# A change to a kernel

A Trainium2 kernel in Tile. Each change is traced through the code before it is run; then its result is given, and at the end why.

## The reference

~~~python
import jax, jax.numpy as jnp
from jax import lax
import numpy as np
D_MODEL = 1024
BATCH = 1
SEQ = 2048
DEPTH = 1
GRID_W = 64
HEAD_DIM = 64
A_HEADS = D_MODEL // (2 * HEAD_DIM)
A_KV_HEADS = A_HEADS // 4
A_WINDOW = 128
A_BLOCK = 128
B_HEADS = D_MODEL // (2 * HEAD_DIM)
B_KH_MAX = 8
B_KW = 16
D_FF = 4 * D_MODEL
EPS = 1e-6
A_WIDTH = A_HEADS * HEAD_DIM
A_KV_WIDTH = A_KV_HEADS * HEAD_DIM
B_WIDTH = B_HEADS * HEAD_DIM
IN_WIDTH = A_WIDTH + 2 * A_KV_WIDTH + 3 * B_WIDTH + 2 * D_MODEL
kernel_name = "hybrid_window_gqa_natten_gated_encoder"
def rms_norm(x, g):
    xf = x.astype(jnp.float32)
    var = jnp.mean(xf * xf, axis=-1, keepdims=True)
    return (xf * lax.rsqrt(var + EPS)).astype(x.dtype) * g
def alibi_slopes(n):
    return 2.0 ** (-8.0 * jnp.arange(1, n + 1, dtype=jnp.float32) / n)
def windowed_gqa(q, k, v, sink):
    b, s, _, d = q.shape
    nb = s // A_BLOCK
    grp = A_HEADS // A_KV_HEADS
    qb = q.reshape(b, nb, A_BLOCK, A_KV_HEADS, grp, d)
    pad = ((0, 0), (A_BLOCK, A_BLOCK), (0, 0), (0, 0))
    kp = jnp.pad(k, pad)
    vp = jnp.pad(v, pad)
    slopes = alibi_slopes(A_HEADS).reshape(A_KV_HEADS, grp)
    sink_f = sink.astype(jnp.float32).reshape(A_KV_HEADS, grp)
    scale = d ** -0.5
    def block(i):
        qi = qb[:, i]
        ki = lax.dynamic_slice_in_dim(kp, i * A_BLOCK, 3 * A_BLOCK, axis=1)
        vi = lax.dynamic_slice_in_dim(vp, i * A_BLOCK, 3 * A_BLOCK, axis=1)
        q_pos = i * A_BLOCK + jnp.arange(A_BLOCK)
        k_pos = (i - 1) * A_BLOCK + jnp.arange(3 * A_BLOCK)
        dist = jnp.abs(q_pos[:, None] - k_pos[None, :])
        valid = (dist <= A_WINDOW) & (k_pos[None, :] >= 0) & (k_pos[None, :] < s)
        sc = jnp.einsum('bqkgd,bskd->bkgqs', qi, ki).astype(jnp.float32) * scale
        sc = sc - slopes[:, :, None, None] * dist.astype(jnp.float32)
        sc = jnp.where(valid, sc, -jnp.inf)
        sink_col = jnp.broadcast_to(sink_f[None, :, :, None, None], sc.shape[:-1] + (1,))
        p = jax.nn.softmax(jnp.concatenate([sc, sink_col], axis=-1), axis=-1)[..., :-1]
        return jnp.einsum('bkgqs,bskd->bqkgd', p.astype(v.dtype), vi)
    out = lax.map(block, jnp.arange(nb))
    return jnp.moveaxis(out, 0, 1).reshape(b, s, A_WIDTH)
def neighborhood_attn(q, k, v, rpb):
    b, s, h, d = q.shape
    rows = s // GRID_W
    kh = min(B_KH_MAX, rows)
    qg = q.reshape(b, rows, GRID_W, h, d)
    kg = k.reshape(b, rows, GRID_W, h, d)
    vg = v.reshape(b, rows, GRID_W, h, d)
    cols = jnp.arange(GRID_W)
    col_start = jnp.clip(cols - B_KW // 2, 0, GRID_W - B_KW)
    col_idx = col_start[:, None] + jnp.arange(B_KW)[None, :]
    dc = col_idx - cols[:, None] + (B_KW - 1)
    rpb_f = rpb.astype(jnp.float32)
    scale = d ** -0.5
    def row(r):
        r0 = jnp.clip(r - kh // 2, 0, rows - kh)
        kr = lax.dynamic_slice_in_dim(kg, r0, kh, axis=1)
        vr = lax.dynamic_slice_in_dim(vg, r0, kh, axis=1)
        kn = kr[:, :, col_idx]
        vn = vr[:, :, col_idx]
        qr = lax.dynamic_index_in_dim(qg, r, axis=1, keepdims=False)
        sc = jnp.einsum('bchd,brckhd->bhcrk', qr, kn).astype(jnp.float32) * scale
        dr = r0 + jnp.arange(kh) - r + (B_KH_MAX - 1)
        bias = rpb_f[:, dr[:, None, None], dc[None, :, :]]
        sc = sc + jnp.transpose(bias, (0, 2, 1, 3))[None]
        p = jax.nn.softmax(sc.reshape(b, h, GRID_W, kh * B_KW), axis=-1)
        p = p.reshape(b, h, GRID_W, kh, B_KW).astype(v.dtype)
        return jnp.einsum('bhcrk,brckhd->bchd', p, vn)
    out = lax.map(row, jnp.arange(rows))
    return jnp.moveaxis(out, 0, 1).reshape(b, s, B_WIDTH)
def setup_inputs(seed: int = 0) -> dict:
    key = jax.random.key(seed)
    ks = jax.random.split(key, 14)
    f32 = jnp.float32
    def nrm(k, shape, scale):
        return jax.random.normal(k, shape, f32) * scale
    return {
        "x": nrm(ks[0], (BATCH, SEQ, D_MODEL), 1.0),
        "norm_mix": 1.0 + nrm(ks[1], (DEPTH, D_MODEL), 0.02),
        "w_in": nrm(ks[2], (DEPTH, D_MODEL, IN_WIDTH), D_MODEL ** -0.5),
        "b_gate": nrm(ks[3], (DEPTH, 2 * D_MODEL), 0.01),
        "sink": nrm(ks[4], (DEPTH, A_HEADS), 0.5),
        "rpb": nrm(ks[5], (DEPTH, B_HEADS, 2 * B_KH_MAX - 1, 2 * B_KW - 1), 0.1),
        "w_proj_a": nrm(ks[6], (DEPTH, A_WIDTH, D_MODEL), A_WIDTH ** -0.5),
        "w_proj_b": nrm(ks[7], (DEPTH, B_WIDTH, D_MODEL), B_WIDTH ** -0.5),
        "w_out": nrm(ks[8], (DEPTH, D_MODEL, D_MODEL), D_MODEL ** -0.5),
        "norm_mlp": 1.0 + nrm(ks[9], (DEPTH, D_MODEL), 0.02),
        "w_up": nrm(ks[10], (DEPTH, D_MODEL, D_FF), D_MODEL ** -0.5),
        "w_down": nrm(ks[11], (DEPTH, D_FF, D_MODEL), D_FF ** -0.5),
        "norm_final": 1.0 + nrm(ks[12], (D_MODEL,), 0.02),
    }
def reference(x, norm_mix, w_in, b_gate, sink, rpb, w_proj_a, w_proj_b, w_out,
              norm_mlp, w_up, w_down, norm_final):
    b, s, _ = x.shape
    sizes = [A_WIDTH, A_KV_WIDTH, A_KV_WIDTH, B_WIDTH, B_WIDTH, B_WIDTH, D_MODEL, D_MODEL]
    offsets = [int(o) for o in np.cumsum(sizes)[:-1]]
    for l in range(DEPTH):
        h = rms_norm(x, norm_mix[l])
        z = h @ w_in[l]
        q_a, k_a, v_a, q_b, k_b, v_b, g_a, g_b = jnp.split(z, offsets, axis=-1)
        y_a = windowed_gqa(q_a.reshape(b, s, A_HEADS, HEAD_DIM),
                           k_a.reshape(b, s, A_KV_HEADS, HEAD_DIM),
                           v_a.reshape(b, s, A_KV_HEADS, HEAD_DIM), sink[l])
        y_b = neighborhood_attn(q_b.reshape(b, s, B_HEADS, HEAD_DIM),
                                k_b.reshape(b, s, B_HEADS, HEAD_DIM),
                                v_b.reshape(b, s, B_HEADS, HEAD_DIM), rpb[l])
        gates = jax.nn.sigmoid((jnp.concatenate([g_a, g_b], axis=-1) + b_gate[l])
                               .astype(jnp.float32)).astype(x.dtype)
        merged = (gates[..., :D_MODEL] * (y_a @ w_proj_a[l])
                  + gates[..., D_MODEL:] * (y_b @ w_proj_b[l]))
        x = x + merged @ w_out[l]
        h2 = rms_norm(x, norm_mlp[l])
        x = x + jnp.square(jax.nn.relu(h2 @ w_up[l])) @ w_down[l]
    return rms_norm(x, norm_final)
_drawn_inputs = setup_inputs
def setup_inputs(seed=0):
    import zlib
    import numpy as np
    out = dict(_drawn_inputs(seed))
    spreads = {}
    factors = {'norm_mix': 8.0,
     'b_gate': 39.19,
     'sink': 8.0,
     'rpb': 6.998,
     'norm_mlp': 9.203,
     'norm_final': 8.252}
    for name, (base, spread) in spreads.items():
        noise = np.random.default_rng([zlib.crc32(name.encode()), seed]).standard_normal(out[name].shape)
        drawn = base * np.exp(spread * noise) if base else spread * noise
        out[name] = __import__('jax').numpy.asarray(drawn.astype(out[name].dtype))
    for name, factor in factors.items():
        out[name] = (out[name] * factor).astype(out[name].dtype)
    return out
~~~

## The kernel

This version passes the check below. Parts that the changes do not touch are left out, as marked.

~~~python
# ... lines 1 to 4 stand in the diff
from concourse.masks import make_identity
from concourse._compat import with_exitstack
F32 = mybir.dt.float32
F32R = mybir.dt.float32r
AF = mybir.ActivationFunctionType
ALU = mybir.AluOpType
PSUM = bass.MemoryType.PSUM
DRAM = bass.MemoryType.DRAM
D = 1024
S = 2048
HD = 64
AH = 8
BH = 8
FF = 4096
EPS = 1e-6
P = 128
KC = D // P
NB = 4
BT = 512
ROWS = 32
GW = 64
NEG = -1.0e30
O_QA, O_KA, O_VA, O_QB, O_KB, O_VB, O_GA, O_GB = 0, 512, 640, 768, 1280, 1792, 2304, 3328
B_R0 = [0, 4, 12, 20]
B_NR = [12, 16, 16, 12]
B_C0 = [0, 8, 24, 40]
B_W = [24, 32, 32, 24]
B_USE = [(0, 1), (0, 2), (0, 2), (1, 2), (1, 2), (2, 2), (2, 2), (3, 1)]
T_ROWS = 26
T_RO = 12
T_COFF = [8, 8, 8, 15]
T_W = [24, 32, 32, 24]
JT = [0, 1, 1, 2]
IT = [0, 1, 1, 2]
def bias_layout():
    off, at = {}, 0
    start = []
    for j in (0, 1, 3):
        start.append(at)
        for i in (0, 1, 3):
            off[(JT[j], IT[i])] = at - start[-1]
            at += B_NR[i] * B_W[j]
        start.append(at)
    return off, start, at
def host_constants():
    import numpy as np
# ... lines 51 to 54 left out
    off, start, total = bias_layout()
    mb = np.zeros((128, total), np.float32)
    at = 0
    for j in (0, 1, 3):
        for i in (0, 1, 3):
# ... lines 60 to 62 left out
            kc = B_C0[j] + np.arange(B_W[j])
            rs = np.clip(r - 4, 0, ROWS - 8)
            cs = np.clip(c - 8, 0, GW - 16)
            okr = (kr[None] >= rs[:, None]) & (kr[None] < rs[:, None] + 8)
            okc = (kc[None] >= cs[:, None]) & (kc[None] < cs[:, None] + 16)
            ok = okr[:, None, :, None] & okc[None, :, None, :]
            n = B_NR[i] * B_W[j]
            mb[:, at : at + n] = np.where(ok.reshape(128, n), np.float32(0), np.float32(NEG))
            at += n
    return da, mb
@with_exitstack
def encoder_layer(ctx, tc, x, norm_mix, w_in, b_gate, sink, rpb, w_pa, w_pb, w_out,
                  norm_mlp, w_up, w_down, norm_final, dist_a, mask_b, out):
    nc = tc.nc
    V, A, G, PE, SY = nc.vector, nc.scalar, nc.gpsimd, nc.tensor, nc.sync
    def pool(name, side=None, space=None, stack=None):
        kw = {"reuse_waits": "tile"} if space is not DRAM else {}
        if side:
            kw["side"] = side
        if space:
            kw["space"] = space
        return (stack or ctx).enter_context(tc.tile_pool(name=name, bufs=1, **kw))
    cp = pool("cp", side="left")
    wp = pool("wp", side="right")
    dp = pool("dp", space=DRAM)
    pp = pool("pp", space=PSUM)
    n_ps = [0]
    def psum(tag, bufs):
        n_ps[0] += 1
        return pp.tile([P, 512], F32, tag=tag, bufs=bufs, name=f"{tag}_{n_ps[0]}")
    n_t = [0]
    def T(pl, shape, dt, tag, bufs):
        n_t[0] += 1
        return pl.tile(shape, dt, tag=tag, bufs=bufs, name=f"{tag}_{n_t[0]}")
    ident = cp.tile([P, P], F32, name="ident")
    make_identity(nc, ident)
    g_mix = cp.tile([P, KC], F32, name="g_mix")
# ... lines 100 to 107 stand in the diff
    def bcast(ap1d, n):
        return bass.AP(ap1d.tensor, ap1d.offset, [[0, P], [1, n]])
    qs_a = [dp.tile([2, P, S], F32, name=f"qs_a{t}") for t in range(4)]
    qs_b = [dp.tile([2, P, S], F32, name=f"qs_b{t}") for t in range(4)]
# ... lines 112 to 118 stand in the diff
    x2d = [dp.tile([BT, D], F32, name=f"x2d{b}") for b in range(NB)]
    tabs = [dp.tile([BH, T_ROWS * w], F32, name=f"tab{n}") for n, w in enumerate((24, 32, 24))]
    pending = []
    def put(dst, src):
        pending.append((dst, src))
    def flush(keep=0):
        while len(pending) > keep:
            A.dma_start(*pending.pop(0))
# ... lines 127 to 139 stand in the diff
        return w[:, c : c + n]
    def mm3(ps, lh, ll, rh, rl, first, last):
        PE.matmul(ps, lh, rh, start=first, stop=False)
        PE.matmul(ps, lh, rl, start=False, stop=False)
        PE.matmul(ps, ll, rh, start=False, stop=last)
    def feature_tile(ps, hl, pages):
        hi, lo = pages
# ... lines 147 to 179 stand in the diff
                                   op0=ALU.mult, op1=ALU.subtract)
    def pages_of(pl, tag, bufs):
        return ([T(pl, [P, 4, BT], F32R, tag, bufs) for _ in range(2)],
                [T(pl, [P, 4, BT], F32R, tag, bufs) for _ in range(2)])
    s_h1 = ExitStack()
    s_h0 = ExitStack()
    s_x = ExitStack()
# ... lines 187 to 207 stand in the diff
            feature_tile(ps, hl, hp[b])
            th = T(wp, [P, BT], F32, "z", 2)
            tl = T(pl, [P, BT], F32, "el", 2)
            if tiled:
                pv = ps.rearrange("p (r j c) -> p j r c", r=8, j=4)
                hv, lv, hr, lr = (flipped(t) for t in (th, tl, th.bitcast(F32R), tl.bitcast(F32R)))
                A.copy(hr, pv)
                V.tensor_tensor(out=lr, in0=pv, in1=hv, op=ALU.subtract)
            else:
                A.activation(th.bitcast(F32R), ps, AF.Copy, scale=scale)
                V.scalar_tensor_tensor(out=tl.bitcast(F32R), in0=ps, scalar=scale, in1=th,
                                       op0=ALU.mult, op1=ALU.subtract)
            flush()
            for e in range(2):
                for z, t in enumerate((th, tl)):
                    put(dst[e, z * 64 : z * 64 + 64, b * BT : (b + 1) * BT], t[e * 64 : e * 64 + 64, :])
            yield
    def v_tile(pl, col, dst):
        hl = slice_of([(cols(w_in[0], col), KC)])
        yield
        for b in range(NB):
            ps = psum("mm", 3)
            feature_tile(ps, hl, hp[b])
            vt = T(wp, [P, BT], F32, "z", 2)
            A.copy(vt, ps)
            p2 = psum("mm", 3)
            for t in range(4):
                PE.transpose(p2[:, t * P : (t + 1) * P], vt[:, t * P : (t + 1) * P], ident)
            flush()
            v2 = T(pl, [P, 4, 2, 2, 64], F32, "v2", 1)
            p2v = p2.rearrange("p (t e d) -> p t e d", t=4, e=2)
            A.copy(v2[:, :, :, 0].bitcast(F32R), p2v)
            V.tensor_tensor(out=v2[:, :, :, 1].bitcast(F32R), in0=p2v, in1=v2[:, :, :, 0], op=ALU.subtract)
            put(dst[b * BT : (b + 1) * BT].rearrange("(t p) e d -> p t (e d)", p=P),
# ... lines 242 to 248 stand in the diff
        if b + 1 < NB:
            make_h(b + 1)
        for f in first:
            next(f, None)
    for f in first:
        next(f, None)
    flush()
    s_x.close()
    s_a = ExitStack()
    ap_ = pool("ap", side="left", stack=s_a)
    rp = rpb[0]
    for n, (w, lo_rel) in enumerate(((24, -8), (32, -8), (24, -15))):
        tb = T(ap_, [BH, T_ROWS, w], F32, "v2", 1)
        G.memset(tb, 0.0)
        ncol = min(w, 15 - lo_rel + 1)
        first = 15 + lo_rel
        SY.dma_start(tb[:, T_RO - 7 : T_RO + 8, 0:ncol], rp[:, :, first : first + ncol])
        SY.dma_start(tabs[n], tb.rearrange("h r w -> h (r w)"))
    dist = T(ap_, [P, 384], F32, "dist", 1)
    SY.dma_start(dist, dist_a)
    bias_a = [None] * 2
    def make_bias_a(g):
        t = T(ap_, [P, 4, 384], F32, "biasa", 1)
# ... lines 272 to 277 stand in the diff
        n = hi - lo
        base = (i - 1) * P
        q = T(ap_, [P, 4, P], F32R, "qa", 2)
        for t in range(2):
            SY.dma_start(q[:, 2 * t : 2 * t + 2, :].bitcast(F32),
                         qs_a[2 * g + t][:, :, i * P : (i + 1) * P].rearrange("e p t -> p e t"))
        ka = T(ap_, [P, 2, 384], F32R, "ka", 2)
        SY.dma_start(ka[:, 0, lo:hi].bitcast(F32), ks_a[g, :, base + lo : base + hi])
        SY.dma_start(ka[0:64, 1, lo:hi].bitcast(F32), ks_a[g, 64:128, base + lo : base + hi])
        SY.dma_start(ka[64:128, 1, lo:hi].bitcast(F32), ks_a[g, 0:64, base + lo : base + hi])
        v = T(ap_, [P, 3, P], F32R, "va", 3)
        SY.dma_start(v[:, c0:c1, :].bitcast(F32),
                     vs_a[base + lo : base + hi, g, :].rearrange("(c p) d -> p c d", p=P))
        s = T(ap_, [P, 4, 384], F32, "sa", 3)
        st = T(ap_, [P, 5, 4], F32, "sta", 4)
        mx, nm, sm, es, ri = (st[:, k, :] for k in range(5))
        for h in range(4):
            ps = psum("s", 2)
            PE.matmul(ps[:, :n], q[:, h, :], ka[:, 0, lo:hi], start=True, stop=False)
            PE.matmul(ps[:, :n], q[:, h, :], ka[:, 1, lo:hi], start=False, stop=True)
            V.tensor_tensor_reduce(out=s[:, h, lo:hi], in0=ps[:, :n], in1=bias_a[g][:, h, lo:hi], scale=1.0,
                                   scalar=sink_t[:, 4 * g + h : 4 * g + h + 1], op0=ALU.add, op1=ALU.max,
                                   accum_out=mx[:, h : h + 1])
        V.tensor_scalar(nm, mx, -1.0, None, ALU.mult)
        V.tensor_tensor(out=es, in0=sink_t[:, 4 * g : 4 * g + 4], in1=nm, op=ALU.add)
        A.activation(es, es, AF.Exp)
        for h in range(4):
            A.activation(s[:, h, lo:hi], s[:, h, lo:hi], AF.Exp, bias=nm[:, h : h + 1], accum_out=sm[:, h : h + 1])
        V.tensor_tensor(out=sm, in0=sm, in1=es, op=ALU.add)
        V.reciprocal(ri, sm)
        for h in range(4):
            G.tensor_scalar(s[:, h, lo:hi], s[:, h, lo:hi], ri[:, h : h + 1], 1.0, ALU.mult, ALU.mult)
        yield
        po = psum("av", 1)
        for c in range(c0, c1):
            pt = psum("pt", 2)
            for h in range(4):
                PE.transpose(pt[:, h * P : (h + 1) * P], s[:, h, c * P : (c + 1) * P], ident)
            ph = T(ap_, [P, 512], F32R, "ph", 3)
            pl = T(ap_, [P, 512], F32R, "pl", 3)
# ... lines 318 to 324 stand in the diff
        flush()
        put(y_a[g].rearrange("(h d) t -> d h t", d=64)[:, :, i * P : (i + 1) * P],
            t.rearrange("d (h q) -> d h q", h=4))
    def chain(gens):
        now = None
        for g in gens:
            next(g)
            if now is not None:
# ... lines 333 to 367 stand in the diff
        for b in blocks:
            ps = psum("mm", 3)
            feature_tile(ps, hl, hp[b])
            z = T(wp, [P, BT], F32, "z", 2)
# ... lines 372 to 381 stand in the diff
    boff, bstart, btotal = bias_layout()
    masks = T(bp, [P, btotal], F32, "masks", 1)
    SY.dma_start(masks, mask_b)
    jstart = {0: bstart[0], 1: bstart[2], 2: bstart[4]}
    jlen = {0: bstart[1] - bstart[0], 1: bstart[3] - bstart[2], 2: bstart[5] - bstart[4]}
    def make_bias_b(h, jt):
        j = (0, 1, 3)[jt]
        w = B_W[j]
        t = T(bp, [P, 1280], F32, "biasb", 2)
        for i in (0, 1, 3):
            n = B_NR[i] * w
            o = boff[(jt, IT[i])]
            first = h * T_ROWS * w + (B_R0[i] - 8 * i - 7 + T_RO) * w + (B_C0[j] - 16 * j - 15 + T_COFF[j])
            src = bass.AP(tabs[jt].tensor, tabs[jt].offset + first, [[w, 8], [1, 16], [1, n]])
            SY.dma_start(t[:, o : o + n], src)
        G.tensor_tensor(out=t[:, : jlen[jt]], in0=t[:, : jlen[jt]],
                        in1=masks[:, jstart[jt] : jstart[jt] + jlen[jt]], op=ALU.add)
        return t
    def load_k(h):
        k = T(bp, [P, S], F32R, "kb", 2)
        SY.dma_start(k.bitcast(F32), ks_b[h // 2][h % 2])
        return k
    def attn_b(h, j, k, bias):
        e, t = h % 2, h // 2
        w, jt = B_W[j], JT[j]
        kp = 4 * w
        q = T(bp, [P, 2, 4, P], F32R, "qb", 3)
        qv = qs_b[t][e].rearrange("p (i j t) -> p i j t", i=4, j=4)[:, :, j, :]
        SY.dma_start(q[:, 0].bitcast(F32), qv)
        SY.dma_start(q[0:64, 1].bitcast(F32), qv[64:128])
# ... lines 412 to 421 stand in the diff
        s = []
        for i in range(4):
            n = B_NR[i] * w
            ps = psum("s", 2)
            for z in range(2):
                PE.matmul(ps[:, :n], q[:, z, i, :], kv[:, B_R0[i] : B_R0[i] + B_NR[i], B_C0[j] : B_C0[j] + w],
                          start=z == 0, stop=z == 1)
            o = boff[(jt, IT[i])]
            si = T(bp, [P, 512], F32, "sb", 10)
            V.tensor_tensor_reduce(out=si[:, :n], in0=ps[:, :n], in1=bias[:, o : o + n], scale=1.0, scalar=-3.0e38,
                                   op0=ALU.add, op1=ALU.max, accum_out=mx[:, i : i + 1])
            s.append(si)
        V.tensor_scalar(nm, mx, -1.0, None, ALU.mult)
        for i in range(4):
            n = B_NR[i] * w
            A.activation(s[i][:, :n], s[i][:, :n], AF.Exp, bias=nm[:, i : i + 1], accum_out=sm[:, i : i + 1])
        V.reciprocal(ri, sm)
        for i in range(4):
            n = B_NR[i] * w
            G.tensor_scalar(s[i][:, :n], s[i][:, :n], ri[:, i : i + 1], 1.0, ALU.mult, ALU.mult)
        yield
        flush()
        po = psum("av", 1)
        first = True
        for pair in range(4):
            pt = psum("pt", 2)
            at, pieces = 0, []
            for c in (2 * pair, 2 * pair + 1):
                i0, ni = B_USE[c]
                for i in range(i0, i0 + ni):
                    rr = (4 * c - B_R0[i]) * w
                    PE.transpose(pt[:kp, at + (i - i0) * P : at + (i - i0 + 1) * P], s[i][:, rr : rr + kp], ident)
                pieces.append((c, i0, ni, at))
                at += ni * P
            ph = T(bp, [P, 512], F32R, "phb", 3)
            pl = T(bp, [P, 512], F32R, "plb", 3)
            A.copy(ph[:kp, :at], pt[:kp, :at])
            V.tensor_tensor(out=pl[:kp, :at], in0=pt[:kp, :at], in1=ph[:kp, :at].bitcast(F32), op=ALU.subtract)
            if pair == 0:
# ... lines 461 to 470 stand in the diff
        put(y_b[t].rearrange("(e d) (i j t) -> e d i j t", e=2, i=4, j=4)[e, :, :, j, :],
            y.rearrange("d (i t) -> d i t", i=4))
    def all_b():
        for h in range(BH):
            k = load_k(h)
            for j in range(4):
                if j != 2:
                    bias = make_bias_b(h, JT[j])
                u = attn_b(h, j, k, bias)
                next(u)
                yield u
    def ahead_of(units, n):
        ready = []
        for u in units:
            ready.append(u)
            if len(ready) > n:
# ... lines 487 to 502 stand in the diff
    pwo = pool("pwo", side="left", stack=s_wo)
    wo = []
    def load_wo(n):
        raw = T(wp, [P, KC, P], F32, "raw", 2)
        rv = raw.rearrange("p k f -> p (k f)")
        SY.dma_start(rv, w_out[0][n * P : (n + 1) * P, :])
        hl = T(pwo, [P, 2, D], F32R, "wo", 8)
        A.copy(hl[:, 0], rv)
        V.tensor_tensor(out=hl[:, 1], in0=rv, in1=hl[:, 0].bitcast(F32), op=ALU.subtract)
        wo.append(hl)
# ... lines 513 to 534 stand in the diff
            hl = slice_of([(cols(w_pa[0], f * P), 4), (cols(w_pb[0], f * P), 4)])
            parts = []
            for n in range(2):
                ps = psum("mm" if n == 0 else "s", 3 if n == 0 else 2)
                for c in range(4):
                    mm3(ps, hl[:, 0, 4 * n + c, :], hl[:, 1, 4 * n + c, :], yh[n][:, c], yl[n][:, c], c == 0, c == 3)
                g = T(wp if n else p4, [P, BT], F32, "z", 2)
                SY.dma_start(g, zg[b][0][n, f * P : (f + 1) * P, :])
                A.activation(g, g, AF.Sigmoid, bias=bg[:, 8 * n + f : 8 * n + f + 1])
                V.tensor_tensor(out=g, in0=ps, in1=g, op=ALU.mult)
                parts.append(g)
            G.tensor_tensor(out=parts[0], in0=parts[0], in1=parts[1], op=ALU.add)
            A.copy(mh[:, f], parts[0])
            V.tensor_tensor(out=ml[:, f], in0=parts[0], in1=mh[:, f].bitcast(F32), op=ALU.subtract)
# ... lines 549 to 591 stand in the diff
    old = None
    for m in range(2):
        acc = []
        for grp in range(NG):
            last = grp == NG - 1
            ats, wds = [], []
            if last and m == 0:
                nxt = x2_tiles(mp, "xin", 8, 2)
                normalised(mp, nxt)
            for f in range(grp * GF, (grp + 1) * GF):
# ... lines 602 to 610 stand in the diff
                    r = T(wp, [P, BT], F32, "z", 2)
                    A.activation(r, ps, AF.Relu)
                    V.tensor_tensor(out=r, in0=r, in1=r, op=ALU.mult)
                    A.copy(at[:, 0, b * BT : (b + 1) * BT], r)
                    G.tensor_tensor(out=at[:, 1, b * BT : (b + 1) * BT], in0=r,
                                    in1=at[:, 0, b * BT : (b + 1) * BT].bitcast(F32), op=ALU.subtract)
                ats.append(at)
                wds.append(wd)
# ... lines 619 to 625 stand in the diff
                    if b == 3:
# ... lines 627 to 633 stand in the diff
                    for n in range(GF):
# ... lines 635 to 641 stand in the diff
        "norm_mlp", "w_up", "w_down", "norm_final"]
_OUTS = [((1, 2048, 1024), "float32")]
def kernel(**inputs):
    import numpy as _np
    import concourse.bacc as _bacc
    import concourse.tile as _tile
    from concourse import mybir as _mybir
    from concourse.bass_utils import run_bass_kernel_spmd as _run
    nc = _bacc.Bacc("TRN2", target_bir_lowering=False, num_devices=1, dynamic_dma_scratch_size=1024)
    arrays, args = {}, []
    named = [(n, _np.ascontiguousarray(inputs[n])) for n in _INS]
    named += list(zip(("dist_a", "mask_b"), host_constants()))
    for name, a in named:
        arrays[f"in_{name}_dram"] = a
        args.append(nc.dram_tensor(f"in_{name}_dram", a.shape, _mybir.dt.from_np(a.dtype), kind="ExternalInput").ap())
    for i, (shape, dtype) in enumerate(_OUTS):
        dt = _mybir.dt.from_np(_np.dtype(dtype))
        args.append(nc.dram_tensor(f"out_{i}_dram", shape, dt, kind="ExternalOutput").ap())
    with _tile.TileContext(nc, schedule_with_timeline_sim=True) as tc:
        encoder_layer(tc, *args)
    r = _run(nc, [arrays], core_ids=[0])
    got = tuple(r.results[0][f"out_{i}_dram"] for i in range(len(_OUTS)))
    return got[0]
~~~

## The check

Each version is built for the chip and then run in the instruction-level simulator with its race detector on. The run must end, and the outputs must be finite and agree with the reference within bounds. A version can fail by a data race, a semaphore race, a deadlock, NaN or inf, wrong values, a read of memory that it has not written, or a refusal by the build. The simulator fills memory that was never written with NaN and refuses most reads of bytes that still belong to an earlier tile. Tile gives a tile its slot at its first write; tiles of one tag take their slots in the order in which the code first writes them, while other ready work may be reordered; a deadlock over slots is found when the kernel is built.

## Change 1, to the kernel above

~~~diff
--- before.py
+++ after.py
@@ -1,4 +1,4 @@
-from contextlib import ExitStack
+from contextlib import ExitStack, nullcontext
 import concourse.bass as bass
 import concourse.tile as tile
 from concourse import mybir
@@ -100,8 +100,11 @@
     g_mlp = cp.tile([P, KC], F32, name="g_mlp")
     bg = cp.tile([P, 16], F32, name="bg")
     sink_t = cp.tile([P, AH], F32, name="sink_t")
-    half = cp.tile([P, 1], F32, name="half")
-    G.memset(half, -0.5)
+    power = cp.tile([P, 1], F32, name="power")
+    G.memset(power, -0.5)
+    warm = cp.tile([P, 1], F32, name="warm")
+    G.memset(warm, 1.0)
+    A.activation(warm, warm, AF.Square)
     def flipped(t):
         (step, n), _ = t.ap
         return bass.AP(t.tensor, t.offset + P - 1, [[step, n], [P, 4], [-16, 8], [-1, 16]])
@@ -112,7 +115,7 @@
     ks_a = dp.tile([2, P, S], F32, name="ks_a")
     ks_b = [dp.tile([2, P, S], F32, name=f"ks_b{t}") for t in range(4)]
     vs_a = dp.tile([S, 2, P], F32, name="vs_a")
-    vs_b = [dp.tile([S, 2, P], F32, name=f"vs_b{t}") for t in range(4)]
+    vs_b = dp.tile([S, BH, P], F32, name="vs_b")
     zg = [[dp.tile([2, D, BT], F32, name=f"zg{b}")] for b in range(NB)]
     y_a = [dp.tile([256, S], F32, name=f"y_a{g}") for g in range(2)]
     y_b = [dp.tile([P, S], F32, name=f"y_b{t}") for t in range(4)]
@@ -127,13 +130,13 @@
     def split_weights(raw, hl):
         A.copy(hl[:, 0], raw)
         G.tensor_tensor(out=hl[:, 1], in0=raw, in1=hl[:, 0].bitcast(F32), op=ALU.subtract)
-    def slice_of(parts):
+    def slice_of(parts, pl=wp):
         raw = T(wp, [P, KC, P], F32, "raw", 2)
         at = 0
         for ap, n in parts:
             SY.dma_start(raw[:, at : at + n, :], ap.rearrange("(k p) f -> p k f", p=P))
             at += n
-        hl = T(wp, [P, 2, KC, P], F32R, "whl", 2)
+        hl = T(pl, [P, 2, KC, P], F32R, "whl", 2 if pl is wp else 1)
         split_weights(raw, hl)
         return hl
     def cols(w, c, n=P):
@@ -147,33 +150,29 @@
         for k in range(KC):
             mm3(ps, hl[:, 0, k, :], hl[:, 1, k, :], hi[k // 4][:, k % 4, :], lo[k // 4][:, k % 4, :],
                 k == 0, k == KC - 1)
+    last_dma = [None]
     def load_tile(pl, tag, bufs, rows):
-        halves = []
+        t = T(pl, [P, D], F32, tag, bufs)
+        last_dma[0] = SY.dma_start(t, rows).ins
+        return t
+    def rstd_of(pl, t):
+        st = T(pl, [P, 4], F32, "st", 4)
+        junk = T(pl, [P, 512], F32, "junk", 1)
         for n in range(2):
-            t = T(pl, [P, BT], F32, tag, bufs)
-            SY.dma_start(t, rows[:, n * BT : (n + 1) * BT])
-            halves.append(t)
-        return halves
-    def rstd_of(pl, halves):
-        st = T(pl, [P, 4], F32, "st", 4)
-        for n, t in enumerate(halves):
-            junk = T(pl, [P, BT], F32, "junk", 1)
-            A.activation(junk, t, AF.Square, accum_out=st[:, n : n + 1])
-        G.tensor_tensor(out=st[:, 2:3], in0=st[:, 0:1], in1=st[:, 1:2], op=ALU.add)
-        G.tensor_scalar(st[:, 2:3], st[:, 2:3], 1.0 / D, EPS, ALU.mult, ALU.add)
-        G.tensor_tensor(out=st[:, 3:4], in0=st[:, 2:3], in1=half, op=ALU.pow)
-        return st[:, 3:4]
+            A.activation(junk, t[:, n * 512 : (n + 1) * 512], AF.Square, accum_out=st[:, n : n + 1])
+        r = st[:, 2 : 3]
+        V.scalar_tensor_tensor(out=r, in0=st[:, 0:1], scalar=D * EPS, in1=st[:, 1:2], op0=ALU.add, op1=ALU.add)
+        G.tensor_tensor(out=r, in0=r, in1=power, op=ALU.pow)
+        return r
     def normalised(pl, tiles):
-        for halves in tiles:
-            r = rstd_of(pl, halves)
-            for t in halves:
-                V.tensor_scalar(t, t, r, None, ALU.mult)
-    def transposed(tiles, gain, pages, tag, bufs):
+        for t in tiles:
+            V.tensor_scalar(t, t, rstd_of(pl, t), float(D) ** 0.5, ALU.mult, ALU.mult)
+    def transposed(tiles, gain, pages, banks):
         hi, lo = pages
         for k in range(KC):
-            ps = psum(tag, bufs)
+            ps = psum(*banks[k % len(banks)])
             for t in range(4):
-                PE.transpose(ps[:, t * P : (t + 1) * P], tiles[t][k // 4][:, (k % 4) * P : (k % 4 + 1) * P], ident)
+                PE.transpose(ps[:, t * P : (t + 1) * P], tiles[t][:, k * P : (k + 1) * P], ident)
             h, l = hi[k // 4][:, k % 4, :], lo[k // 4][:, k % 4, :]
             A.activation(h, ps, AF.Copy, scale=gain[:, k : k + 1])
             V.scalar_tensor_tensor(out=l, in0=ps, scalar=gain[:, k : k + 1], in1=h.bitcast(F32),
@@ -187,21 +186,22 @@
     h1 = pool("h1", side="left", stack=s_h1)
     h0 = pool("h0", side="left", stack=s_h0)
     xp = pool("xp", side="left", stack=s_x)
-    with nc.allow_non_contiguous_dma(reason="small per-feature vectors"):
-        A.dma_start(g_mix, norm_mix[0].rearrange("(k p) -> p k", p=P))
-        A.dma_start(g_mlp, norm_mlp[0].rearrange("(k p) -> p k", p=P))
-        A.dma_start(bg, b_gate[0].rearrange("(k p) -> p k", p=P))
-    A.dma_start(sink_t, bcast(sink[0], AH))
     xf = x[0]
     hp = []
     def make_h(b):
         pg = pages_of(h1 if b else h0, "hT", 12 if b else 4)
-        tiles = [load_tile(xp, "xin", 16, xf[b * BT + t * P : b * BT + (t + 1) * P]) for t in range(4)]
+        tiles = [load_tile(xp, "xin", 8, xf[b * BT + t * P : b * BT + (t + 1) * P]) for t in range(4)]
+        if b == 0:
+            with tc.issue_after(last_dma[0]), nc.allow_non_contiguous_dma(reason="small per-feature vectors"):
+                SY.dma_start(g_mix, norm_mix[0].rearrange("(k p) -> p k", p=P))
+                SY.dma_start(g_mlp, norm_mlp[0].rearrange("(k p) -> p k", p=P))
+                SY.dma_start(bg, b_gate[0].rearrange("(k p) -> p k", p=P))
+                SY.dma_start(sink_t, bcast(sink[0], AH))
         normalised(xp, tiles)
-        transposed(tiles, g_mix, pg, "pt", 2)
+        transposed(tiles, g_mix, pg, (("pt", 2), ("s", 2), ("pt", 2), ("s", 2), ("av", 1)))
         hp.append(pg)
-    def qk_tile(pl, col, dst, scale, tiled=False):
-        hl = slice_of([(cols(w_in[0], col), KC)])
+    def qk_tile(pl, col, dst, scale, tiled=False, whl=wp):
+        hl = slice_of([(cols(w_in[0], col), KC)], whl)
         yield
         for b in range(NB):
             ps = psum("mm", 3)
@@ -242,7 +242,7 @@
                 v2.rearrange("p t e z d -> p t (e z d)"))
             yield
     make_h(0)
-    first = [qk_tile(xp, O_KA, ks_a, 1.0), v_tile(xp, O_VA, vs_a)]
+    first = [qk_tile(xp, O_KA, ks_a, 1.0), v_tile(xp, O_VA, vs_a), qk_tile(xp, O_QA, qs_a[0], 0.125, whl=xp)]
     for f in first:
         next(f)
     for b in range(NB):
@@ -272,6 +272,7 @@
         for h in range(4):
             G.tensor_scalar(t[:, h], dist, 2.0 ** -(4 * g + h + 1), 1.0, ALU.mult, ALU.mult)
         bias_a[g] = t
+    done = []
     def attn_a(g, i):
         c0, c1 = (1 if i == 0 else 0), (2 if i == 15 else 3)
         lo, hi = c0 * P, c1 * P
@@ -318,7 +319,8 @@
             A.copy(ph, pt)
             V.tensor_tensor(out=pl, in0=pt, in1=ph.bitcast(F32), op=ALU.subtract)
             PE.matmul(po, v[:, c, :], ph, start=c == c0, stop=False)
-            PE.matmul(po, v[:, c, :], pl, start=False, stop=c == c1 - 1)
+            last = PE.matmul(po, v[:, c, :], pl, start=False, stop=c == c1 - 1).ins
+        done.append(last)
         t = T(ap_, [64, 512], F32, "ya", 2)
         A.copy(t, po[64:128, :])
         V.tensor_tensor(out=t, in0=po[0:64, :], in1=t, op=ALU.add)
@@ -333,35 +335,42 @@
                 yield from now
             now = g
         yield from now
-    def drive(units, filler, share, ahead=1):
+    def drive(units, ahead=1):
         live = []
-        for n, u in enumerate(units):
+        for u in units:
             next(u)
             live.append(u)
             if len(live) > ahead:
                 next(live.pop(0), None)
-            for _ in range(share(n)):
-                next(filler, None)
         for u in live:
             next(u, None)
+    def paced(filler, total, rest, lag):
+        for n in range(total):
+            at = n * 32 // (total - rest) - lag if n < total - rest else 31
+            with tc.issue_after(done[at]) if at >= 0 else nullcontext():
+                next(filler, None)
+        for _ in filler:
+            pass
+        del done[:]
     def all_a():
         for g in range(2):
             make_bias_a(g)
             for i in range(16):
                 yield attn_a(g, i)
     flush()
-    for _ in chain([qk_tile(ap_, O_QA, qs_a[0], 0.125), qk_tile(ap_, O_QA + P, qs_a[1], 0.125)]):
+    for _ in chain([qk_tile(ap_, O_QA + P, qs_a[1], 0.125)]):
         pass
     flush()
     dense = [qk_tile(ap_, O_QA + 2 * P, qs_a[2], 0.125), qk_tile(ap_, O_QA + 3 * P, qs_a[3], 0.125)]
     for t in range(4):
         dense.append(qk_tile(ap_, O_QB + t * P, qs_b[t], 1.0, tiled=True))
         dense.append(qk_tile(ap_, O_KB + t * P, ks_b[t], 0.125))
-        dense.append(v_tile(ap_, O_VB + t * P, vs_b[t]))
     fill = chain(dense)
-    drive(all_a(), fill, lambda n: 2 if n % 4 != 3 else 1)
-    for _ in fill:
-        pass
+    drive(all_a())
+    last_a = done[-1]
+    paced(fill, 36, 0, 5)
+    flush()
+    s_a.close()
     def gate_tile(f, blocks):
         hl = slice_of([(cols(w_in[0], O_GA + f * P), KC)])
         yield
@@ -372,10 +381,33 @@
             A.copy(z, ps)
             A.dma_start(zg[b][0][f // 8, (f % 8) * P : (f % 8 + 1) * P, :], z)
             yield
-    for _ in chain(gate_tile(f, (0,)) for f in range(16)):
+    gates_0 = chain(gate_tile(f, (0,)) for f in range(16))
+    s_v = ExitStack()
+    vp = pool("vp", side="left", stack=s_v)
+    with tc.issue_after(last_a):
+        for _ in range(4):
+            next(gates_0)
+    hl = T(vp, [P, 2, KC, BT], F32R, "whl", 1)
+    for half in range(2):
+        raw = T(vp, [P, 4, BT], F32, "raw", 2)
+        SY.dma_start(raw, w_in[0][half * BT : half * BT + BT, O_VB : O_VB + BT].rearrange("(k p) f -> p k f", p=P))
+        split_weights(raw, hl[:, :, 4 * half : 4 * half + 4])
+    for tok in range(0, S, P):
+        ps = psum("mm", 3)
+        hi, lo = hp[tok // BT]
+        at = slice(tok % BT, tok % BT + P)
+        for k in range(KC):
+            mm3(ps, hi[k // 4][:, k % 4, at], lo[k // 4][:, k % 4, at], hl[:, 0, k, :], hl[:, 1, k, :], k == 0, k == KC - 1)
+        v2 = T(vp, [P, BH, 2, 64], F32, "v2", 2)
+        pv = ps.rearrange("p (e d) -> p e d", e=BH)
+        A.copy(v2[:, :, 0].bitcast(F32R), pv)
+        V.tensor_tensor(out=v2[:, :, 1].bitcast(F32R), in0=pv, in1=v2[:, :, 0], op=ALU.subtract)
+        flush()
+        put(vs_b[tok : tok + P], v2.rearrange("p e z d -> p e (z d)"))
+    flush()
+    s_v.close()
+    for _ in gates_0:
         pass
-    flush()
-    s_a.close()
     s_h0.close()
     s_b = ExitStack()
     bp = pool("bp", side="left", stack=s_b)
@@ -412,10 +444,10 @@
         SY.dma_start(q[64:128, 1].bitcast(F32), qv[0:64])
         yield
         v = T(bp, [P, 8, P], F32R, "vb", 2)
-        vsrc = vs_b[t].rearrange("(c r w) e d -> c r w e d", r=4, w=GW)
+        vsrc = vs_b.rearrange("(c r w) e d -> c r w e d", r=4, w=GW)
         for r in range(4):
             SY.dma_start(v[r * w : (r + 1) * w].bitcast(F32),
-                         vsrc[:, r, B_C0[j] : B_C0[j] + w, e, :].rearrange("c w d -> w c d"))
+                         vsrc[:, r, B_C0[j] : B_C0[j] + w, h, :].rearrange("c w d -> w c d"))
         st = T(bp, [P, 4, 4], F32, "stb", 4)
         mx, nm, sm, ri = (st[:, n, :] for n in range(4))
         kv = k.rearrange("p (r c) -> p r c", c=GW)
@@ -461,10 +493,11 @@
                 pieces.reverse()
             for c, i0, ni, o in pieces:
                 for z, src in enumerate((ph, pl)):
-                    PE.matmul(po[:, i0 * P : (i0 + ni) * P], v[:kp, c, :],
+                    last = PE.matmul(po[:, i0 * P : (i0 + ni) * P], v[:kp, c, :],
                               src[:kp, o : o + ni * P], start=first, stop=(c == 7 and z == 1),
-                              skip_group_check=True)
+                              skip_group_check=True).ins
                     first = False
+        done.append(last)
         y = T(bp, [64, BT], F32, "yb", 2)
         A.copy(y, po[64:128, :])
         V.tensor_tensor(out=y, in0=po[0:64, :], in1=y, op=ALU.add)
@@ -487,16 +520,32 @@
                 yield ready.pop(0)
         yield from ready
     fill = chain(gate_tile(f, (1, 2, 3)) for f in range(16))
-    for _ in range(2):
-        next(fill)
-    drive(ahead_of(all_b(), 1), fill, lambda n: 2 if n % 3 == 0 else 1)
+    drive(ahead_of(all_b(), 1))
     flush()
     s_b.close()
     pg_r = pool("pg_r", side="right")
     s_4 = ExitStack()
     p4 = pool("p4", side="right", stack=s_4)
-    for _ in fill:
-        pass
+    def load_y(b):
+        yh, yl = [], []
+        for n in range(2):
+            h = T(pg_r, [P, 4, BT], F32R, "page", 4)
+            l = T(pg_r, [P, 4, BT], F32R, "page", 4)
+            for c in range(4):
+                raw = T(p4, [P, BT], F32, "yraw", 2)
+                src = (y_a[c // 2][(c % 2) * P : (c % 2 + 1) * P] if n == 0 else y_b[c])[:, b * BT : (b + 1) * BT]
+                SY.dma_start(raw, src)
+                hc, lc = h[:, c], l[:, c]
+                if n == 1:
+                    raw = flipped(raw)
+                    hc, lc = (t.rearrange("p (r j c) -> p j r c", r=8, j=4) for t in (hc, lc))
+                A.copy(hc, raw)
+                V.tensor_tensor(out=lc, in0=raw, in1=hc.bitcast(F32), op=ALU.subtract)
+            yh.append(h)
+            yl.append(l)
+        return yh, yl
+    first_y = load_y(0)
+    paced(fill, 48, 6, 4)
     s_h1.close()
     h2e = pool("h2e", side="left")
     s_wo = ExitStack()
@@ -513,22 +562,7 @@
     def x2_tiles(pl, tag, bufs, b):
         return [load_tile(pl, tag, bufs, x2d[b][t * P : (t + 1) * P]) for t in range(4)]
     for b in range(NB):
-        yh, yl = [], []
-        for n in range(2):
-            h = T(pg_r, [P, 4, BT], F32R, "page", 4)
-            l = T(pg_r, [P, 4, BT], F32R, "page", 4)
-            for c in range(4):
-                raw = T(p4, [P, BT], F32, "yraw", 2)
-                src = (y_a[c // 2][(c % 2) * P : (c % 2 + 1) * P] if n == 0 else y_b[c])[:, b * BT : (b + 1) * BT]
-                SY.dma_start(raw, src)
-                hc, lc = h[:, c], l[:, c]
-                if n == 1:
-                    raw = flipped(raw)
-                    hc, lc = (t.rearrange("p (r j c) -> p j r c", r=8, j=4) for t in (hc, lc))
-                A.copy(hc, raw)
-                V.tensor_tensor(out=lc, in0=raw, in1=hc.bitcast(F32), op=ALU.subtract)
-            yh.append(h)
-            yl.append(l)
+        yh, yl = first_y if b == 0 else load_y(b)
         mh = T(p4, [P, KC, BT], F32R, "mh", 1)
         ml = T(p4, [P, KC, BT], F32R, "ml", 1)
         for f in range(8):
@@ -549,43 +583,45 @@
             if b == 0:
                 load_wo(f)
         if b == NB - 1:
-            tiles = x2_tiles(p4, "xr", 10, 1)
+            tiles = x2_tiles(p4, "xr", 5, 1)
             normalised(p4, tiles)
             h2_second = pages_of(pg_r, "page", 4)
-            transposed(tiles, g_mlp, h2_second, "av", 1)
+            transposed(tiles, g_mlp, h2_second, (("av", 1),))
         tiles = []
         for t in range(4):
             row0 = b * BT + t * P
-            halves = load_tile(p4, "xr", 10, xf[row0 : row0 + P])
+            xt = load_tile(p4, "xr", 5, xf[row0 : row0 + P])
             for c in range(2):
-                xt = halves[c]
+                xc = xt[:, c * BT : (c + 1) * BT]
                 ps = psum("pt", 2)
                 for k in range(KC):
                     mm3(ps, mh[:, k, t * P : (t + 1) * P], ml[:, k, t * P : (t + 1) * P],
                         wo[k][:, 0, c * BT : (c + 1) * BT], wo[k][:, 1, c * BT : (c + 1) * BT], k == 0, k == KC - 1)
-                V.tensor_tensor(out=xt, in0=ps, in1=xt, op=ALU.add)
-                flush()
-                put(x2d[b][t * P : (t + 1) * P, c * BT : (c + 1) * BT], xt)
-            tiles.append(halves)
+                V.tensor_tensor(out=xc, in0=ps, in1=xc, op=ALU.add)
+            flush()
+            put(x2d[b][t * P : (t + 1) * P], xt)
+            tiles.append(xt)
         if b == 0:
             h2_first = pages_of(h2e, "h2e", 4)
             flush()
             normalised(p4, tiles)
-            transposed(tiles, g_mlp, h2_first, "av", 1)
+            transposed(tiles, g_mlp, h2_first, (("av", 1),))
     flush()
     s_4.close()
     s_wo.close()
     mp = pool("mp", side="left")
     gf = mp.tile([P, D], F32, name="gf")
     SY.dma_start(gf, bcast(norm_final, D))
+    G.tensor_scalar(gf, gf, float(D) ** 0.5, 1.0, ALU.mult, ALU.mult)
     def finish(m, acc):
         for t in range(8):
             r = rstd_of(mp, acc[t])
+            row0 = (8 * m + t) * P
             for c in range(2):
-                V.scalar_tensor_tensor(out=acc[t][c], in0=acc[t][c], scalar=r,
+                half = acc[t][:, c * BT : (c + 1) * BT]
+                V.scalar_tensor_tensor(out=half, in0=half, scalar=r,
                                        in1=gf[:, c * BT : (c + 1) * BT], op0=ALU.mult, op1=ALU.mult)
-                row0 = (8 * m + t) * P
-                SY.dma_start(out[0, row0 : row0 + P, c * BT : (c + 1) * BT], acc[t][c])
+                SY.dma_start(out[0, row0 : row0 + P, c * BT : (c + 1) * BT], half)
     GF = 2
     NG = FF // P // GF
     pages = [h2_first, h2_second]
@@ -602,9 +638,9 @@
                 hl = slice_of([(cols(w_up[0], f * P), KC)])
                 raw = T(mp, [P, D], F32, "rawd", 2)
                 SY.dma_start(raw, w_down[0][f * P : (f + 1) * P, :])
-                wd = T(mp, [P, 2, D], F32R, "wd", 4)
+                wd = T(mp, [P, 2, D], F32R, "wd", 3)
                 split_weights(raw, wd)
-                at = T(mp, [P, 2, 2 * BT], F32R, "at", 4)
+                at = T(mp, [P, 2, 2 * BT], F32R, "at", 3)
                 for b in range(2):
                     ps = psum("mm", 3)
                     feature_tile(ps, hl, pages[b])
@@ -619,7 +655,7 @@
             if grp == 0:
                 if old is not None:
                     finish(0, old)
-                acc = x2_tiles(mp, "acc", 17, 2 * m) + x2_tiles(mp, "acc", 17, 2 * m + 1)
+                acc = x2_tiles(mp, "acc", 8, 2 * m) + x2_tiles(mp, "acc", 8, 2 * m + 1)
             if last and m == 0:
                 pages = []
                 for b in (2, 3):
@@ -627,7 +663,7 @@
                         nxt = x2_tiles(mp, "xin", 8, 3)
                         normalised(mp, nxt)
                     pages.append(pages_of(h2e, "h2e", 4) if b == 2 else pages_of(pg_r, "page", 4))
-                    transposed(nxt, g_mlp, pages[-1], "av", 1)
+                    transposed(nxt, g_mlp, pages[-1], (("mm", 3),))
             for t in range(8):
                 for c in range(2):
                     ps = psum("s" if c else "pt", 2)
@@ -635,7 +671,8 @@
                         mm3(ps, ats[n][:, 0, t * P : (t + 1) * P], ats[n][:, 1, t * P : (t + 1) * P],
                             wds[n][:, 0, c * BT : (c + 1) * BT], wds[n][:, 1, c * BT : (c + 1) * BT],
                             n == 0, n == GF - 1)
-                    V.tensor_tensor(out=acc[t][c], in0=ps, in1=acc[t][c], op=ALU.add)
+                    half = acc[t][:, c * BT : (c + 1) * BT]
+                    V.tensor_tensor(out=half, in0=ps, in1=half, op=ALU.add)
         old = acc
     finish(1, acc)
 _INS = ["x", "norm_mix", "w_in", "b_gate", "sink", "rpb", "w_proj_a", "w_proj_b", "w_out",
~~~

### Trace

1. The diff, hunk by hunk.
- Imports: `nullcontext`.
- Constants: `half` becomes `power`; a `warm` [P,1] tile gets a Square activation.
- `vs_b`: four DRAM tiles become one [S, BH, P].
- `slice_of` takes a pool; its `whl` has one buffer outside `wp`.
- `load_tile` gives one [P, D] tile and records the DMA; `rstd_of`, `normalised` and `transposed` are rewritten, with several PSUM tags.
- `make_h`: the small loads move to SY behind the x loads; `xin` 8.
- `first` gains the `qs_a[0]` tile.
- `attn_a` records its last matmul in `done`.
- `drive` loses filler and share; `paced` is new.
- Phase A: the eager chain shrinks to `qs_a[1]`; `v_tile` leaves `dense`; `drive(all_a())` stands before `paced(fill, 36, 0, 5)`; `s_a` closes earlier.
- Block 0 gates straddle a new `vp` stage that makes `vs_b`.
- `attn_b`: new `vs_b` indexing, `done`.
- Phase B: `drive`, then `load_y(0)`, then `paced(fill, 48, 6, 4)`.
- Tail: `xr` 5, `acc` 8, `wd` and `at` 3, gain folded into `gf`.

2. Norm arithmetic. The new r is (s0 + D·EPS + s1)^-0.5, which is (mean + EPS)^-0.5 / sqrt(D). `normalised` multiplies by `float(D) ** 0.5`, restoring it. `finish` multiplies by `gf`, scaled by `G.tensor_scalar(gf, gf, float(D) ** 0.5, 1.0, ...)`. Operands are SBUF only, so GpSimd is legal. `power` and `warm` are memset before they are read. The values agree.

3. Are the small vectors written before use? `g_mix`, `bg` and `sink_t` are loaded inside `make_h(0)`, before `transposed(tiles, g_mix, ...)`. `last_dma[0]` is an SY instruction, and the loads are on SY too, so the NoSync edge points backwards on that queue. No cycle follows.

4. PSUM tags in `transposed`: ("pt",2), ("s",2), ("av",1), ("mm",3) keep their buffer counts, 2+2+1+3 = 8 banks. Eight transposes in `make_h` take indices k % 5, and each tile is evacuated by A and V before its slot returns.

5. `first` in the x stage. Each generator loads weights on the first `next`, then one block per `make_h`. `qk_tile(xp, O_QA, qs_a[0], 0.125, whl=xp)` has its own `whl` of 8 KiB in `xp`, so the two `wp` slots serve the other two. Four blocks and a last `next` finish each, so `qs_a[0]` is complete after the final `flush()`.

6. Phase A, by source order. Which q tiles does the attention read?
`SY.dma_start(q[:, 2 * t : 2 * t + 2, :].bitcast(F32), qs_a[2 * g + t]...)`.
For g = 0 these are `qs_a[0]` and `qs_a[1]`; for g = 1, `qs_a[2]` and `qs_a[3]`.
Writers: `qs_a[0]` in step 5; `qs_a[1]` in `chain([qk_tile(ap_, O_QA + P, qs_a[1], 0.125)])` and the `flush()` after it. `qs_a[2]` and `qs_a[3]` are the first two entries of `dense`, which only becomes the generator `fill`. Building a generator emits nothing.

7. Running `drive(all_a())`. The new loop takes each u from `units`, calls `next(u)`, and never touches a filler.
- Unit 0: g = 0, i = 0, reads `qs_a[0]` and `qs_a[1]` columns 0..127: written.
- Unit 15: g = 0, i = 15, the same tiles: written.
- Unit 16: g = 1, i = 0, reads `qs_a[2]` and `qs_a[3]` columns 0..127. At this point no `next(fill)` has run, so no `put` into either tile has been traced.
- Unit 31 reads columns 1920..2047 of the same two tiles, still with no writer.
Only afterwards does `paced(fill, 36, 0, 5)` trace `qk_tile(... qs_a[2] ...)`.

8. Could something order the writes first anyway? In the old code the filler advanced two blocks per unit for n % 4 != 3, seven per four units: 28 blocks by unit 16, beyond the eight for `qs_a[2]` and `qs_a[3]`. That advance has gone with the `share` loop. Tile derives dependences from the order of accesses as traced, so a write traced after a read becomes a write-after-read edge: the put waits for the read. `tc.issue_after(done[at])` only adds NoSync edges that hold filler work behind attention matmuls: n = 0 gives at = -5, no edge; n = 6 gives 6·32//36 - 5 = 0. Reordering of ready work cannot place the write ahead of a read it must follow. So all 16 units of g = 1 read DRAM that nothing has written.

9. `ks_a` and `vs_a` are written in `first`, and `y_a` later by `put`, so the q load is the only broken source in this phase. The q bytes arriving are the NaN fill in simulation, if the access is not refused outright; they would go on to `PE.matmul(ps[:, :n], q[:, h, :], ...)`.

10. Remaining places. `fill` yields 10 tiles × 4 = 40 blocks; the paced 36 plus the trailing `for _ in filler` consume all, and `done` has 32 entries with at ≤ 35·32//36 - 5 = 26. `last_a = done[-1]` is taken before `del done[:]`. Phase B: 48 blocks, at = n·32//42 - 4 up to 27, then 31 for the last six; 32 units exist.

11. The `vp` stage: matmul stationary h pages [128 × 128 tokens], moving weights 512 wide, one bank; `v2` viewed as [e, z, d] goes to [tok, e, (z d)], and `attn_b` reads `vs_b[..., h, :]`. Space in KiB: pages 128, `wp` 28, `vp` 32 + 16 + 8 = 56, `cp` about 1: 213. With `dynamic_dma_scratch_size=1024` out of 224, about 10 remain.

12. `load_y(0)` reads `y_a` and `y_b` after `drive` and `flush()`, so all are written in traced order. In the MLP, `acc` has 8 slots and `finish(0, old)` is traced before the next eight are loaded; `wd` and `at` with three slots cover GF = 2.

13. Weighing. The reads of `qs_a[2]` and `qs_a[3]` in units 16 to 31 precede any write in traced order, on every schedule. The expected outcome is a failure as a read of never-written memory. A build refusal, a slot deadlock over a tile read before its first write, or the same fault showing up as NaN are the less likely labels. No other fault was found that would be met earlier.

Verdict before the run: it reads memory that it has not written, or goes out of bounds (chance of passing: 3 in 100).

### Result

The version produced NaN or inf.

~~~text
NonfiniteError: qs_a2_82 has 32768 nan elements, 100%
~~~

## Trying a fix

Steps 6 to 8 found this fault. The message names `qs_a2`, i.e. `qs_a[2]`; its 32768 elements are 2 × 128 × 128, exactly one unit's q load, all unwritten. Both `qs_a[2]` and `qs_a[3]` need their writers traced before `drive(all_a())`; the eager chain already serves `qs_a[1]`.

~~~diff
--- before.py
+++ after.py
@@ -359,8 +359,8 @@
                 yield attn_a(g, i)
     flush()
-    for _ in chain([qk_tile(ap_, O_QA + P, qs_a[1], 0.125)]):
+    for _ in chain([qk_tile(ap_, O_QA + t * P, qs_a[t], 0.125) for t in (1, 2, 3)]):
         pass
     flush()
-    dense = [qk_tile(ap_, O_QA + 2 * P, qs_a[2], 0.125), qk_tile(ap_, O_QA + 3 * P, qs_a[3], 0.125)]
+    dense = []
     for t in range(4):
         dense.append(qk_tile(ap_, O_QB + t * P, qs_b[t], 1.0, tiled=True))
@@ -369,5 +369,5 @@
     drive(all_a())
     last_a = done[-1]
-    paced(fill, 36, 0, 5)
+    paced(fill, 32, 0, 5)
     flush()
     s_a.close()
~~~

The chain and its `flush()` now trace every put into `qs_a[1]` to `qs_a[3]` before any attention unit reads them. `dense` keeps eight tiles, so 32 blocks; `at` is n - 5, at most 26 of 32 entries in `done`. Tags and slot counts stay, so space is unchanged. The remaining risk is a fault in the new `vp` stage, phase B or the tail that the early NaN hid; the printed layouts and orders there look consistent. Chance of passing: 87 in 100.

The patched version passed the check.

The run confirms the cause and the cure, in simulation, since the patched version was not run on a chip. The message's 32768 elements are not "exactly one unit's q load": a unit makes two, `for t in range(2)`, and this is one. The try also asks for more than is needed where it wants these writers traced before `drive(all_a())`: their eight blocks, with a `flush()` after them, traced between the g = 0 and g = 1 units would also put every write ahead of its read. The hunks were not tested alone.

## Why change 1 failed

A load from a DRAM tile depends on the writes traced before it, so the writes of the bytes that a load needs must be traced ahead of that load; pacing edges cannot supply that. In the kernel before the change the `next(filler, None)` calls inside `drive` supplied it.

The code settles harm on a chip: these loads would fetch whatever the DRAM held, so heads 4 to 7 of attention A would be computed from wrong queries. That is not run.

The trace in hindsight. The cause was found; step 13 named the wrong symptom. Steps 6 to 8 decided it, and they hold: the g = 1 units read two tiles for which "no `next(fill)` has run".

Step 13 is false where it expects "a failure as a read of never-written memory" and ranks "NaN" among "the less likely labels". The run reported NaN elements, as the check's NaN fill foretells and as step 9 had already written.

The first result said nothing of the values in the later stages of steps 10 to 12. The patched version ran through them and passed, so the check met no other fault there. Step 4 miscounts, without effect on the outcome: each `make_h` fills eight PSUM tiles with four transposes each, so it makes 32 transposes and not "Eight".

To carry over. When filler work is moved from between units to after them, list what the filler alone writes, and check that each unit still comes later in program order than the writes of the bytes that it reads.
